# A change to a kernel

A Trainium2 kernel in raw Bass. Each change is traced through the code before it is run; then its result is given, and at the end why.

## The inputs

From the reference program:

~~~python
D_MODEL = 1024
BATCH = 1
SEQ = 256
DEPTH = 2
CHUNK = 64
D_PLE = 256
N_EVEN = (DEPTH + 1) // 2
N_ODD = DEPTH // 2
D_FF = 2816
A_HEADS = 8
A_KV_HEADS = 2
A_GROUP = A_HEADS // A_KV_HEADS
A_HEAD_DIM = 64
A_WIDTH = A_HEADS * A_HEAD_DIM
A_KV_WIDTH = A_KV_HEADS * A_HEAD_DIM
A_WINDOW = 128
A_PREV_CHUNKS = A_WINDOW // CHUNK
B_WIDTH = 512
B_BLOCKS = 8
B_BLOCK = B_WIDTH // B_BLOCKS
B_CONV = 4
RG_C = 8.0
AB_PROJ = A_WIDTH + 2 * A_KV_WIDTH + 2 * B_WIDTH
C_HEADS = 8
C_HEAD_DIM = 128
C_WIDTH = C_HEADS * C_HEAD_DIM
C_CONV = 4
C_PROJ = 4 * C_WIDTH + 2 * C_HEADS
DN_ALPHA = (2.0 * DEPTH) ** 0.25
DN_BETA = (8.0 * DEPTH) ** -0.25
LN_EPS = 1e-5
NORM_EPS = 1e-6
NEG = -1e30
GRID_W = 64
CTX_LEN = 256
HEAD_DIM = 64
A_GROUP_2 = A_HEADS // A_KV_HEADS
B_HEADS = 8
NA_ROWS = 8
NA_COLS = 16
Q_BLOCK = 128
ROPE_THETA = 10000.0
MLA_HEADS = 16
MLA_Q_LORA = 768
MLA_KV_LORA = 256
MLA_NOPE_DIM = 64
MLA_ROPE_DIM = 32
MLA_V_DIM = 64
CONV_WIDTH = 3
N_MOD = 6
EPS = 1e-6
def setup_inputs(seed=0):
    out = dict(first_inputs(seed))
    for name, value in second_inputs(seed + 1).items():
        if name != "x":
            out[name + "_2"] = value
    return out
def setup_inputs(seed=0):
    import zlib
    import numpy as np
    out = dict(_drawn_inputs(seed))
    spreads = {}
    factors = {'ple_bg': 8.0,
     'a_sinks': 8.0,
     'b_conv_b': 5.25,
     'b_ba': 8.0,
     'b_bx': 8.0,
     'c_norm_g': 8.0,
     'ctx_2': 5.83,
     'l0_q_gain_2': 8.0,
     'l0_k_gain_2': 8.0,
     'l0_rpb_2': 27.446,
     'l0_ln1_b_2': 2.795,
     'l0_conv_b_2': 8.0,
     'l0_ln2_b_2': 2.795,
     'l1_cq_gain_2': 8.0,
     'l1_ckv_gain_2': 8.0,
     'l1_w_uq_2': 5.629,
     'l1_ln1_b_2': 2.929,
     'l1_conv_b_2': 36.611,
     'l1_ln2_b_2': 2.867}
    for name, (base, spread) in spreads.items():
        noise = np.random.default_rng([zlib.crc32(name.encode()), seed]).standard_normal(out[name].shape)
        drawn = base * np.exp(spread * noise) if base else spread * noise
        out[name] = jnp.asarray(drawn.astype(out[name].dtype))
    for name, factor in factors.items():
        out[name] = (out[name] * factor).astype(out[name].dtype)
    return out
~~~

## The kernel

This version passes the check below. Parts that the changes do not touch are left out, as marked.

~~~python
from contextlib import ExitStack
import numpy as np
import concourse.bass as bass
from concourse import mybir
F32 = mybir.dt.float32
F32R = mybir.dt.float32r
ACT = mybir.ActivationFunctionType
ALU = mybir.AluOpType
AX = mybir.AxisListType
P = 128
D = 1024
KC = D // P
T = 256
F = 2816
NT = F // P
NPAIR = NT // 2
# ... lines 17 to 24 left out
STREAM = [
    ("ffn1_0", 3 * NPAIR), ("ab_in", 7), ("alibi", 2), ("ab_out", 4), ("ffn2_0", 3 * NPAIR),
    ("ple_p_0", 1), ("ple_g_0", 4),
    ("ffn1_1", 3 * NPAIR), ("c_g", 1), ("c_k", 4), ("c_v", 4), ("c_q", 4), ("c_z", 4), ("c_out", 4), ("ffn2_1", 3 * NPAIR),
    ("ple_p_1", 1), ("ple_g_1", 4),
    ("ada", 32), ("l0_in", 9), ("rpb", 2), ("l0_out", 4),
    ("l0_ffn", 4 * NPAIR + 6), ("l1_in", 5), ("l1_uq", 6), ("l1_ukv", 2), ("l1_out", 4), ("l1_ffn", 3 * NPAIR),
# ... lines 32 to 38 left out
PARAMS = (
# ... lines 40 to 45 left out
    + [(f"l{i}_cw", 3 * NT) for i in range(2)] + [(f"l{i}_cb", NT) for i in range(2)]
# ... lines 47 to 62 left out
RING = 5
SECTIONS = ([("ffn1_0", 33), ("ab_in", 7), ("alibi", 2), ("ab_out", 4), ("ffn2_0", 33), ("ple_p_0", 1), ("ple_g_0", 4), ("ffn1_1", 33),
             ("c_k", 1), ("c_g", 1), ("c_k", 3), ("c_v", 4), ("c_q", 4), ("c_z", 4), ("c_out", 4), ("ffn2_1", 33), ("ple_p_1", 1),
             ("ple_g_1", 4), ("l0_in", 9), ("rpb", 2), ("l0_out", 4), ("l0_ffn", 56),
             ("l1_in", 5), ("l1_uq", 6), ("l1_ukv", 2), ("l1_out", 4), ("l1_ffn", 33)])
ADA_PAIRS = range(2, 10)
FFNS = ["ffn1_0", "ffn2_0", "ffn1_1", "ffn2_1", "l0", "l1"]
RAW = {"ab_in": {6: 3}, "ple_p_0": {0: 8}, "c_g": {0: 1}, "ple_p_1": {0: 8},
       "l0_in": {0: 2, 1: 2, 2: 2, 3: 2, 4: 2, 5: 2, 6: 2, 7: 4, 8: 0}, "l0_out": {0: 10, 1: 2, 2: 2, 3: 2},
       "l1_in": {0: 2, 1: 2, 2: 2, 3: 2, 4: 1}, "l1_uq": dict.fromkeys(range(6), 2), "l1_ukv": {0: 8, 1: 8},
       "l1_out": dict.fromkeys(range(4), 2)}
SPLIT = {"ab_in": [0, 1, 2, 3, 4, 5], "ab_out": [0, 1, 2, 3], "ple_g_0": [0, 1, 2, 3], "ple_g_1": [0, 1, 2, 3],
         **{name: [0, 1, 2, 3] for name in ("c_k", "c_v", "c_q", "c_z", "c_out")}}
LOADS = []
FREED = []
FIRST = {}
AT = {}
ADA_AT = []
TILES = []
TAKEN = []
TILE0 = {}
RAW0 = {}
BUF = []
PREV = []
def _plan():
    raw = ffn = proj = 0
    for name, count in SECTIONS:
        n0 = len(LOADS)
        if name == "l0_ffn":
            FIRST["l0"], TILE0["l0"] = n0, len(TILES)
            t0, load = len(TILES), n0
            for k in range(NPAIR):
                slots, down = [load, load + 1], load + 2
                LOADS.extend(ROW[name] + r for r in (2 * k, 2 * k + 1, 2 * NPAIR + k, 3 * NPAIR + k))
                FREED.extend(("wl", t0 + 5 * k + 3 + j) for j in range(2))
                ADA_AT.extend((down, load + 3))
                FREED.extend(("ada", len(ADA_AT) - 1 + j) for j in range(2))
                load += 4
                for half in range(2):
# ... lines 102 to 110 stand in the diff
                        LOADS.append(ROW[name] + 4 * NPAIR + k // 2)
# ... lines 112 to 120 stand in the diff
        if count == 3 * NPAIR:
            key, at = FFNS[ffn], []
            FIRST[key], TILE0[key] = n0, len(TILES)
            for j in range(count):
                at.append(len(LOADS))
                LOADS.append(ROW[name] + j)
                FREED.append(("wl", TILE0[key] + 6 * (j // 3) + (2, 5, 6)[j % 3]))
                if ffn < 4 and j % 3 == 2 and j // 3 in ADA_PAIRS:
                    LOADS.append(ROW["ada"] + len(ADA_AT))
                    ADA_AT.append(len(LOADS) - 1)
                    FREED.append(("ada", len(ADA_AT)))
            for t in range(NT):
                for k in range(3):
                    TILES.append((at[3 * (t // 2) + (2 if k == 2 else t % 2)], k == 2, t % 2 if k == 2 else k))
                    TAKEN.append(("dn", NT * min(ffn, 4) + t + 1) if k == 2 else ("gu", NT * ffn + t + 1))
            ffn += 1
            continue
        j0 = sum(1 for section, _ in AT if section == name)
        if j0 == 0:
            FIRST[name] = n0
            TILE0[name], RAW0[name] = len(TILES), raw
        for j in range(j0, j0 + count):
            AT[name, j] = n0 + j - j0
            LOADS.append(ROW[name] + j)
            if j in SPLIT.get(name, ()):
                for half in range(2):
                    proj += 1
                    TILES.append((AT[name, j], name == "ab_out", half))
                    TAKEN.append(("pj", proj))
                FREED.append(("wl", len(TILES)))
            elif name in ("alibi", "rpb"):
                FREED.append(("scored", 2 * (j + 1) if name == "alibi" else 12 + 4 * (j + 1)))
            else:
                raw += RAW[name][j]
                FREED.append(("raw", raw))
    first, last, both = TILE0["c_k"], TILE0["c_out"] + 8, TILE0["l0"]
    turn = {"ffn1_1": 0, "ffn2_1": 4, "l1": 0}
    gate = TILE0["ple_g_1"]
    for i in range(len(TILES)):
        name = max((k for k in reversed(TILE0) if TILE0[k] <= i), key=TILE0.get)
        if name == "ple_g_1":
            BUF.append((4, 5, 2, 3, 4, 5, 0, 1)[i - gate])
        elif first <= i < last:
            BUF.append((i - first) % 4)
        elif both <= i < both + 7 * NPAIR:
            BUF.append((i - both) % 4)
        else:
            BUF.append((i - TILE0[name] + turn[name]) % NB if name in turn else i % NB)
        PREV.append(max((j for j in range(i) if BUF[j] == BUF[i]), default=None))
# ... lines 170 to 205 left out
def build_program(nc, wstream, params, consts, xin, cin, pin, wab, crow, out):
    with ExitStack() as top:
# ... lines 208 to 238 left out
        PT_ = put("PT_", [2, 2, T])
# ... lines 240 to 269 left out
        high_part, low_part = sem("high_part_done"), sem("low_part_done")
        proj_done, raw_done = sem("proj_tile_done"), sem("raw_tile_done")
        gate_up_done, down_done = sem("gate_up_done"), sem("down_done")
        ada_done, in_cond = sem("ada_slot_done"), [sem("in_cond_x"), sem("in_cond_ctx")]
# ... lines 274 to 296 left out
        signal = {"wl": low_part, "pj": proj_done, "gu": gate_up_done, "dn": down_done, "ada": ada_done,
# ... lines 298 to 310 left out
        def tile_of(i):
            n, down, half = TILES[i]
            if down:
# ... lines 314 to 318 left out
        def act_high(i):
            act.wait_ge(*loaded(TILES[i][0]))
            if PREV[i] is not None:
                name, value = TAKEN[PREV[i]]
                act.wait_ge(signal[name], value)
# ... lines 324 to 328 left out
        def act_high_half(i, h):
# ... lines 330 to 332 left out
            else:
                act.wait_ge(*loaded(TILES[i][0]))
# ... lines 335 to 377 left out
        def tile_done(i):
            name, value = TAKEN[i]
            return signal[name], value
        def act_cond(j):
            act.dma_start(cond[j][:, :], crow[:, j, :]).then_inc(in_cond[j], 16)
        def act_cond_silu(j, load):
            act.wait_ge(in_cond[j], 16 * load)
# ... lines 385 to 402 left out
        def dve_ada_x(k, u):
            a = 4 * len(ADA_PAIRS) + 2 * k + (u > 0)
            block = 16 + 3 * k + u
            if u == 1:
                dve.wait_ge(*loaded(ADA_AT[a]))
            if block < 48:
                done = dve_ada(a, (1, 0, 1)[u], 1, block, 0)
                if u != 1 or block == 47:
                    done.then_inc(ada_done, 1)
# ... lines 412 to 673 left out
        def pe_ffn(f, name):
# ... lines 675 to 701 left out
            def down(t):
                pe.wait_ge(low_part, i0 + 3 * t + 3)
                pe.wait_ge(hidden_low, NT * f + t + 1)
                for o in range(KC):
                    mm = three(ps[:, o // 2, (o % 2) * T:(o % 2 + 1) * T], i0 + 3 * t + 2, hh[:, t % 2, :],
                               hl[:, t % 2, :], o, start=(t == 0 and o % 2 == 0))
                    if t == NT - 1 and o in (1, 3, 5):
# ... lines 709 to 712 left out
            down(0)
            for t in range(2, NT):
                gate_up(t)
                down(t - 1)
            down(NT - 1)
        def act_ffn(f, name, src, conv=None, ahead=0, after=()):
            i0 = TILE0[name]
            if f:
                act.wait_ge(gate_up_done, NT * f)
# ... lines 722 to 733 left out
            def hidden(t):
                n, k, gate = NT * f + t, t % 4, ps[:, 4 + t % 4, 0:T]
# ... lines 736 to 738 left out
                else:
                    v = NT * (f - 4) + t
                    act.activation(cg[:, k, :], gate, ACT.Identity, scale=pcol(f"l{conv}_cw", NT + t),
# ... lines 742 to 746 left out
            def residual(part):
# ... lines 748 to 750 left out
                elif src is None:
                    act_residual_of_gained(name, c0, c1)
                elif part:
# ... lines 754 to 758 left out
            for t in range(1, NT):
                if t + 1 < NT:
# ... lines 761 to 766 left out
                if t + 1 < NT:
# ... lines 768 to 776 left out
        def dve_ffn(f, name, src, coef, conv=None, ahead=0, after=(), beside=None):
# ... lines 778 to 786 left out
            def hidden(t):
                n, k = NT * f + t, t % 4
                gate, up = ps[:, 4 + k, 0:T], ps[:, 4 + k, T:2 * T]
                if conv is not None:
                    v = NT * (f - 4) + t
# ... lines 792 to 795 left out
                    dve.scalar_tensor_tensor(cg[:, k, 0:T - 1], gate[:, 1:T], pcol(f"l{conv}_cw", 2 * NT + t),
# ... lines 797 to 806 left out
            for t in range(1, NT):
                if t + 1 < NT:
# ... lines 809 to 814 left out
                if t + 1 < NT:
# ... lines 816 to 821 left out
            for c in range(KC):
                if c % 2 == 0:
                    dve.wait_ge(*((down_bank, 3 * min(f, 4) + c // 2 + 1) if c < 6 else
                                  (down_done, NT * (min(f, 4) + 1))))
# ... lines 826 to 1008 left out
        def pe_mixer_ab():
            t0 = TILE0["ab_in"]
            def bank(u):
                if 4 <= u < 12:
                    pe.wait_ge(ab_out_v, u - 3)
                elif u >= 12:
# ... lines 1015 to 1048 left out
        def act_mixer_ab():
# ... lines 1050 to 1054 left out
            for t in range(12):
# ... lines 1056 to 1062 left out
                if t >= 8:
                    act.wait_ge(*tile_done(t0 + t))
# ... lines 1065 to 1106 left out
        def dve_mixer_ab():
# ... lines 1108 to 1114 left out
            def convolve(t):
                xt = ab_xb[:, t, :]
                vdone(dve.tensor_scalar(xt, ab_bx[:, t, 0:T], pcol("b_cw", t), pcol("b_cb", t), ALU.mult, ALU.add))
                for tap in range(1, 4):
                    s = dve.scalar_tensor_tensor(xt, ab_bx[:, t, tap:tap + T], pcol("b_cw", tap * 4 + t), xt,
                                                 ALU.mult, ALU.add)
                    if tap < 3:
                        vdone(s)
                    elif t == 3:
                        s.then_inc(*lru_v("conv"))
                    else:
                        vdone(s)
            dve.memset(ab_bx[:, :, 0:3], 0.0)
            z, bg = ab_y[:, 4:8, :], ab_bg[:, :, :]
            for t in range(12):
# ... lines 1130 to 1135 left out
                if t < 8:
                    dve.wait_ge(*tile_done(t0 + t))
                    dst = ab_bx[:, t, 3:T + 3] if t < 4 else ab_bg[:, t - 4, :]
                    dve.tensor_copy(dst, row(t % 4)).then_inc(ab_out_v, 1)
                if 4 <= t < 8:
                    convolve(t - 4)
# ... lines 1142 to 1189 left out
            for c in range(KC):
                if c % 2 == 0:
                    dve.wait_ge(*((ab_bank, c // 2 + 1) if c < 6 else tile_done(t1 + 7)))
# ... lines 1193 to 1196 left out
        def dve_add_branch(section, name, t, coef, half=0):
            if t == 0:
                dve.wait_ge(z_scaled, ZIN[{"l0_1x": "even", "l0_1c": "even", "l1_1": "odd"}.get(name, name)])
            if section in SPLIT:
                dve.wait_ge(*tile_done(TILE0[section] + t))
# ... lines 1202 to 1231 left out
        def act_ple(i):
# ... lines 1233 to 1242 left out
            for t in range(8):
                act.wait_ge(*tile_done(t0 + t))
# ... lines 1245 to 1330 left out
        S = [None, put("c_S1", [8, P], over=("big", 40960)), put("c_S2", [8, P], over=("big", 45056)),
             put("c_S3", [8, P], over=("hsc", 0))]
# ... lines 1333 to 1377 left out
        def pe_mixer_c():
            t0 = TILE0["c_k"]
            def tile(t):
                if t == 31:
                    pe.wait_ge(*c_o_a.at("ln0"))
                elif t >= 26:
                    pe.wait_ge(c_z_a, t - 25)
                elif t >= 2:
# ... lines 1386 to 1600 left out
                if t >= 4:
                    pe.wait_ge(z_done, Z0["c"] + t - 3)
                pe_tile(TILE0["c_out"] + t, t % 4, x=xo)
        def act_mixer_c():
            t0 = TILE0["c_k"]
            def tap(t):
                act.wait_ge(*tile_done(t0 + t))
                act.activation(c_tile(t), row(t % 2), ACT.Copy, scale=pcol("c_cw", 72 + c_channel(t))).then_inc(c_tap, 1)
            def silu(t):
                act.wait_ge(c_conv, t + 1)
                act.activation(c_tile(t), c_tile(t), ACT.Silu).then_inc(c_silu, 1)
            def square_k(k):
                act.wait_ge(c_silu, 2 * k + 2)
                act.activation(flat(c_ksq, k), flat(c_k, k), ACT.Square).then_inc(c_squared, 1)
            def copied(name, dst, bank):
                for g in G2:
                    act.wait_ge(*c_inv_p.at((name, g)))
                    act.activation(dst[:, g, :, :], heads_of(4 + 2 * g + bank), ACT.Copy).then_inc(*c_inv_a((name, g)))
            def square_o(c, b):
                act.wait_ge(*c_o_p.at(f"o{c}"))
                act.activation(o_sq[:, c, :, :], heads_of(b), ACT.Square, scale=P ** -0.5).then_inc(*c_o_a(f"sq{c}"))
            def norm_o(c, b):
                act.wait_ge(*c_o_p.at(f"var{c}"))
                rn = o_sq[:, c, :, :]
                act.activation(rn, heads_of(b), ACT.Ln, bias=c_eps[:, 1:2]).then_inc(*c_o_a(f"ln{c}"))
                act.wait_ge(*c_o_a.at(f"ln{c}"))
                act.activation(rn, rn, ACT.Exp, scale=-0.5).then_inc(*c_o_a(f"rn{c}"))
            act.activation(g_alog, pcol("c_alog", 0, 8), ACT.Exp).then_inc(*c_gate_a("alog"))
            act_high(t0 + 2)
            act_high(t0 + 3)
            tap(0)
            tap(1)
            act.wait_ge(*c_gate_v.at("neg"))
            act.activation(g_e, g_e, ACT.Exp).then_inc(*c_gate_a("exp"))
            act.wait_ge(*c_gate_a.at("exp"))
            act.activation(g_e, g_e, ACT.Ln, bias=ones[:, 0:1]).then_inc(*c_gate_a("ln"))
            act_high(t0 + 4)
            act.wait_ge(*c_gate_v.at("sp"))
# ... lines 1639 to 1658 stand in the diff
                act.activation(c_eg[:, :, cs(2 + n)], heads_of(4 + 2 * n), ACT.Exp).then_inc(*c_gate_a(f"eg{2 + n}"))
            silu(0)
            silu(1)
            tap(5)
            act_high(t0 + 9)
            silu(2)
            silu(3)
            square_k(0)
            tap(6)
            act_high(t0 + 10)
            silu(4)
            square_k(1)
            silu(5)
            tap(7)
            act_high(t0 + 11)
            silu(6)
            square_k(2)
            silu(7)
            square_k(3)
            tap(8)
            act_high(t0 + 12)
            tap(9)
            act.preload_act_table_set("natural_log_exp_and_others")
            act.wait_ge(*c_gate_p.at("sum"))
            act.activation(k_log, ps[:, 7, 0:16], ACT.Ln, bias=c_eps[:, 0:1]).then_inc(*c_gate_a("log"))
            act.wait_ge(*c_gate_a.at("log"))
            act.activation(k_inv, k_log, ACT.Exp, scale=-1.0).then_inc(*c_gate_a("b2"))
            act.wait_ge(*c_gate_v.at("b2"))
            act.activation(k_inv, k_log, ACT.Exp, scale=0.5).then_inc(*c_gate_a("inv"))
            act_high(t0 + 13)
            silu(8)
            tap(10)
            act_high(t0 + 14)
            silu(9)
            silu(10)
            tap(11)
            copied("L", L, 1)
            act_high(t0 + 15)
            silu(11)
            tap(12)
# ... lines 1699 to 1702 left out
            tap(13)
# ... lines 1704 to 1706 left out
            tap(14)
# ... lines 1708 to 1710 left out
            tap(15)
# ... lines 1712 to 1714 left out
            tap(16)
            act_high(t0 + 20)
            silu(16)
            tap(17)
# ... lines 1719 to 1721 left out
            tap(18)
# ... lines 1723 to 1725 left out
            tap(19)
            act_high(t0 + 23)
            silu(19)
            tap(20)
# ... lines 1730 to 1732 left out
            tap(21)
# ... lines 1734 to 1736 left out
            tap(22)
            act_high(t0 + 26)
            silu(22)
            tap(23)
# ... lines 1741 to 1746 left out
            def z_tile(t):
                act.wait_ge(*tile_done(t0 + 24 + t))
# ... lines 1749 to 1796 left out
        def dve_mixer_c():
            t0 = TILE0["c_k"]
            def convolve(t):
                x, y = row(t % 2), c_tile(t)
                dve.wait_ge(c_tap, t + 1)
                for back in range(1, 4):
                    s = dve.scalar_tensor_tensor(y[:, back:T], x[:, 0:T - back],
                                                 pcol("c_cw", 24 * (3 - back) + c_channel(t)), y[:, back:T], ALU.mult,
                                                 ALU.add)
                    if back < 3:
                        vdone(s)
                s.then_inc(c_conv, 1)
# ... lines 1809 to 1832 left out
                    dve.tensor_tensor(V[r, QS[q], g, :], V[r, QS[q], g, :],
                                      ps[r, 5 + 2 * q, :].rearrange("p (h n) -> p h n", n=P),
                                      ALU.subtract).then_inc(*c_scan_v(("v", c, q)))
            def decayed_state(c):
                for q in G2:
                    gl = g_gl.rearrange("p (h c) -> p h c", c=4)[:, QS[q], c - 1]
                    if c == 2:
                        dve.wait_ge(c_s1, q + 1)
                    else:
                        dve.wait_ge(*c_scan_v.at(("S", c - 1, q)))
                    dve.tensor_tensor(S[c][:, QS[q], :], S[c - 1][:, QS[q], :], per_head(gl, P),
                                      ALU.mult).then_inc(*c_scan_v(("gS", c, q)))
            def state(c):
                for q in G2:
                    dve.wait_ge(*c_scan_p.at(("Kv", c - 1, q)))
                    dve.wait_ge(*c_scan_v.at(("gS", c, q)))
                    dve.tensor_tensor(S[c][:, QS[q], :], S[c][:, QS[q], :], quad_of(5 + 2 * q),
                                      ALU.add).then_inc(*c_scan_v(("S", c, q)))
            def attention(g):
                dve.wait_ge(c_att_p, g + 1)
                dve.tensor_tensor(attnT[:, g, :, :], eD[:, g, :, :], heads_of(2), ALU.mult).then_inc(c_att_v, 1)
            def decayed_q(k):
                dve.wait_ge(c_silu, 24)
                dve.tensor_tensor(flat(c_eg, k), flat(c_eg, k), flat(c_q, k), ALU.mult).then_inc(c_qg, 1)
            def scaled_o(c, b):
                dve.wait_ge(*c_o_a.at(f"rn{c}"))
                dve.tensor_tensor(c_o[:, :, cs(c)], heads_of(b), o_sq[:, c, :, :], ALU.mult).then_inc(*c_o_v(f"r{c}"))
            def gated_o(k):
                pair = flat(c_o, k)
                dve.scalar_tensor_tensor(pair, pair, pcol("c_ng"), flat(c_z, k), ALU.mult,
                                         ALU.mult).then_inc(*c_o_v(f"z{k}"))
            def o_low(k):
                dve.wait_ge(x_high, 4 * XSPLITS.index("c2") + k + 1)
                c = slice(2 * k, 2 * k + 2)
                dve.tensor_tensor(xo[:, c, 1, :], c_o[:, c, :], xo[:, c, 0, :].bitcast(F32), ALU.subtract).then_inc(x_low, 1)
            dve.memset(c_eps[:, 0:1], 1e-6)
            dve.memset(c_eps[:, 1:2], P * 1e-12).then_inc(*c_gate_v("eps"))
            dve_x("ffn1_1")
# ... lines 1871 to 1876 stand in the diff
            dve.tensor_tensor(halves_of(g_u[:, 16:32]), gates[:, :, 8:16],
# ... lines 1878 to 1884 stand in the diff
            dve.scalar_tensor_tensor(halves_of(g_g), halves_of(g_u[:, 16:32]), -1.0,
                                     g_alog.unsqueeze(1).broadcast_to([P, 2, 8]), ALU.mult, ALU.mult
                                     ).then_inc(*c_gate_v("g"))
            dve_low(t0 + 4)
            dve.wait_ge(*c_gate_v.at("g"))
            dve.tensor_tensor(E[:, :, :, :].rearrange("p a h n -> p (a h) n"), per_head(g_g, CH),
                              const("upto64").unsqueeze(1).broadcast_to([P, 16, CH]), ALU.mult).then_inc(*c_gate_v("E"))
            dve_low(t0 + 5)
            convolve(2)
            dve_low(t0 + 6)
            convolve(3)
            dve_low(t0 + 7)
            convolve(4)
            for g in G2:
                dve.wait_ge(*c_gate_a.at(f"eD{g}"))
                dve.tensor_tensor(eD[:, g, :, :], eD[:, g, :, :], wide(const("upto64")), ALU.mult
                                  ).then_inc(*c_gate_v(f"eDm{g}"))
            dve_low(t0 + 8)
            convolve(5)
            dve.wait_ge(*c_gate_a.at("eg3"))
            dve.tensor_copy(g_gl.rearrange("p (h c) -> p h c", c=4), c_eg[:, :, CH - 1:T:CH]).then_inc(*c_gate_v("gl"))
            dve_low(t0 + 9)
            convolve(6)
            dve_low(t0 + 10)
            convolve(7)
            dve_low(t0 + 11)
            convolve(8)
            dve_low(t0 + 12)
            convolve(9)
            dve.wait_ge(*c_gate_a.at("b2"))
            dve.tensor_tensor(k_b2, g_beta, k_inv, ALU.mult).then_inc(*c_gate_v("b2"))
            dve.wait_ge(*c_gate_v.at("b2"))
            dve.tensor_tensor(k_left, g_exp[:, 16:32], k_b2, ALU.mult).then_inc(*c_gate_v("left"))
            for g in G2:
                dve.tensor_tensor(eD[:, g, :, :], eD[:, g, :, :], per_head(k_b2[:, 8 * g:8 * g + 8], CH), ALU.mult
                                  ).then_inc(*c_gate_v(f"eD{g}"))
            for g in G2:
                dve.wait_ge(*c_inv_p.at(("kk", g)))
# ... lines 1923 to 1926 left out
            convolve(10)
# ... lines 1928 to 1932 left out
            convolve(11)
# ... lines 1934 to 1938 left out
            convolve(12)
# ... lines 1940 to 1944 left out
            convolve(13)
            added("Y1", 0)
            dve_low(t0 + 17)
            convolve(14)
# ... lines 1949 to 1951 left out
            convolve(15)
# ... lines 1953 to 1957 left out
            convolve(16)
# ... lines 1959 to 1961 left out
            convolve(17)
            k_tokens(2)
            dve_low(t0 + 21)
            convolve(18)
            k_tokens(3)
            dve_low(t0 + 22)
            convolve(19)
# ... lines 1969 to 1971 left out
            convolve(20)
            v_tokens(1)
            dve_low(t0 + 24)
            convolve(21)
            v_tokens(2)
            dve_low(t0 + 25)
            convolve(22)
# ... lines 1979 to 1981 left out
            convolve(23)
# ... lines 1983 to 2027 left out
            for t in range(8):
# ... lines 2029 to 2033 left out
                elif t + 2 < 8:
# ... lines 2035 to 2061 left out
        def act_slot_high(s):
# ... lines 2063 to 2067 left out
            elif s >= 2 and s != 6:
# ... lines 2069 to 2259 left out
        def dve_even_mixer():
# ... lines 2261 to 2266 left out
                dve.wait_ge(e_rs_a, u + 1)
                dst, tile, rn = E_Q[u](), ps[:, E_BANK[u], :], e_rn[:, u % 2, :]
                if u < 4:
                    vdone(dve.scalar_tensor_tensor(dst, tile, pcol("q_gain"), rn, ALU.mult, ALU.mult))
                    dve.tensor_scalar(dst, dst, 0.125, None, ALU.mult).then_inc(e_norm_v, 1)
                else:
                    dve.scalar_tensor_tensor(dst, tile, pcol("k_gain"), rn, ALU.mult, ALU.mult).then_inc(e_norm_v, 1)
                if u in (0, 2):
                    dve_slot_low(2 + u // 2)
            dve.wait_ge(e_norm_v, 5)
            dve_slot_low(4)
            dve_slot_low(5)
            for t in range(5):
                if t == 2:
                    dve_slot_low(6)
                elif t == 4:
                    dve_slot_low(7)
                    dve_slot_low(8)
                dve.wait_ge(e_rot_p, t + 1)
                if t:
                    dve.wait_ge(e_rope_v, t)
                dve_rope(E_Q[t]()[:, 0:T], ps[:, 4 + t % 2, 0:T], const("cosA"), const("sinA"), e_tmp[:, :], e_rope_v)
            dve_ln_columns(((0, "l0_ln1g", "l0_ln1b", 0, 3), (1, "l0_ln2g", "l0_ln2b", 1, 0)), slice(0, 2))
            idle = lambda: None
            def y_low(j, q):
                c = slice(2 * q, 2 * q + 2)
                dve.wait_ge(e_y_high, 4 * j + q + 1)
                dve.tensor_tensor(e_yl[:, j, c, :], e_y[:, j, c, :], e_yh[:, j, c, :].bitcast(F32),
                                  ALU.subtract).then_inc(e_y_low, 1)
            dve_attention(att_e, att_f, beside=[idle] * 19 + [lambda: dve_slot_low(9), lambda: dve_slot_low(10), idle]
                          + [lambda q=q: y_low(0, q) for q in range(4)])
            dve_slot_low(11)
            dve_slot_low(12)
            for q in range(4):
                y_low(1, q)
        fh, fl = put("fh", [2, 2, T], F32R, ("big", 65536)), put("fl", [2, 2, T], F32R, ("PT_", 0))
        fsg, fcg = put("fsg", [2, 2, T], over=("hsc", 0)), put("fcg", [2, 2, T], over=("hsc", 4096))
# ... lines 2304 to 2315 stand in the diff
                pe.matmul(out, fwh[:, w, c, :], hi, start=start, stop=False, skip_group_check=True)
                pe.matmul(out, fwl[:, w, c, :], hi, start=False, stop=False, skip_group_check=True)
                return pe.matmul(out, fwh[:, w, c, :], lo, start=False, stop=True, skip_group_check=True)
            def gate_up_tile(t, k):
                return F0 + 5 * (t // 2) + 2 * (t % 2) + k
            def gate_or_up(t, k, j=None):
                b, i = 4 + 2 * (t % 2) + k, gate_up_tile(t, k)
                out, x = (ps[:, b, :], slice(0, 2)) if j is None else (ps[:, b, j * T:(j + 1) * T], j)
                pe.wait_ge(low_part, i + 1)
                for c in range(KC):
# ... lines 2326 to 2332 stand in the diff
                    mm = three(ps[:, o, :], i, 4 * (t % 2) + o, fh[:, t % 2, :, :], fl[:, t % 2, :, :], start=(t == 0))
                if t % 2:
                    mm.then_inc(proj_done, 1)
# ... lines 2336 to 2342 stand in the diff
                for o in range(4):
                    for u in range(2):
                        mm = three(ps[:, 4 + 2 * j + o // 2, (o % 2) * T:(o % 2 + 1) * T], i, 4 * u + o,
                                   hi[:, u, :], lo[:, u, :],
                                   start=(k == 0 and u == 0 and o % 2 == 0))
                    if k == NPAIR - 1 and o == 1:
                        mm.then_inc(f_bank, 1)
                mm.then_inc(proj_done, 1)
            pe.wait_ge(*x_split("l0_x"))
            gate_or_up(0, 0, 0)
            pe_mean("l0_1c")
            gate_or_up(0, 1, 0)
            gate_or_up(1, 0, 0)
            pe_variance("l0_1c")
            gate_or_up(1, 1, 0)
            for c in range(KC):
                if c % 2 == 0:
                    pe.wait_ge(x_low, x_parts("l0_c") + c // 2 + 1)
                for k in range(2):
                    mm = three(ps[:, 4 + k, T:2 * T], gate_up_tile(0, k), c, xc[:, 1, c, 0, :], xc[:, 1, c, 1, :],
                               start=(c == 0))
            mm.then_inc(gate_up_done, 1)
            gate_or_up(1, 0, 1)
            gate_or_up(1, 1, 1).then_inc(gate_up_done, 1)
            down(0)
            for t in range(2, NT):
# ... lines 2369 to 2376 stand in the diff
                if k == 0:
                    pe_mean("l0_2x")
                if k == 4:
                    pe_variance("l0_2x")
        def act_both_ffn():
            act.wait_ge(raw_done, RAW0["l0_out"] + 8)
            act_high(F0)
            for q in range(4):
                act_square("l0_1x", q)
            act.preload_act_table_set("natural_log_exp_and_others")
            act_high(F0 + 1)
            act.wait_ge(ln_cols_made, 1)
            act_factor("l0_1x")
            for c in range(KC):
                act_x_high("l0_1x", c)
            act_residual("l0_1x")
            act.wait_ge(raw_done, RAW0["l0_out"] + 16)
            act_high(F0 + 2)
            act_high(F0 + 3)
            for q in range(4):
                act_square("l0_1c", q)
            act_factor("l0_1c")
            for c in range(KC):
                act_x_high("l0_1c", c)
            def hidden(t, ahead=()):
                k, n = t % 2, G0 + t
                act.wait_ge(gate_up_done, n + 1)
                act.activation(fcg[:, k, :, :], ps[:, 4 + 2 * k, :].rearrange("p (j n) -> p j n", j=2), ACT.Identity,
# ... lines 2405 to 2410 stand in the diff
                act.wait_ge(hidden_done, n + 1)
# ... lines 2412 to 2421 stand in the diff
            hidden(0, [F0 + 4])
            act_high(F0 + 5)
            hidden(1)
            act_residual("l0_1c")
            act_high(F0 + 6)
            act_high(F0 + 7)
            for t in range(2, NT):
                hidden(t)
                i = F0 + 5 * (t // 2)
                if t % 2 == 0:
                    act_high(i + 3)
                    act_high(i + 4)
                    act_high(i + 5)
                elif t < NT - 1:
# ... lines 2436 to 2446 stand in the diff
                if m + 2 < 2 * NPAIR:
                    act_high(B0 + m + 2)
                k = m - NPAIR
                if k in (1, 2):
                    act_square("l0_2x", 2 * k - 2)
                    act_square("l0_2x", 2 * k - 1)
                if k == 5:
                    act_factor("l0_2x")
                if 6 <= k < 10:
                    act_modulated("l0_2x", 2 * (k - 6))
                    act_modulated("l0_2x", 2 * (k - 6) + 1)
            act_residual("l0_2x")
        def act_modulated(name, c):
            g, b = ln_cols(name, c)
            act.wait_ge(z_normed, 4 * LN_LATE.index(name) + c // 2 + 1)
            act.activation(H[:, ln_half(name), c, :], Z[:, ln_half(name), c, :], ACT.Identity, scale=g,
                           bias=b).then_inc(h_made, 1)
        def dve_last_branch(j, o):
            y = ps[:, o, j * T:(j + 1) * T] if o < 4 else ps[:, 4 + 2 * j + (o - 4) // 2, (o % 2) * T:(o % 2 + 1) * T]
            z = Z[:, j, o, :]
            dve.scalar_tensor_tensor(z, y, MOD[:, 0, 40 + o, j:j + 1], z, ALU.mult, ALU.add).then_inc(z_done, 1)
        def dve_both_ffn():
            def branch(j, t):
                name = ("l0_1x", "l0_1c")[j]
                dve_add_branch("l0_out", name, t, MOD[:, 0, 16 + t, j:j + 1], j)
                if t % 2:
                    dve_pair(name, t // 2)
            dve.wait_ge(ln_cols_made, 1)
            for t in range(8):
                branch(0, t)
            dve_low(F0)
            for q in range(4):
                dve_centre("l0_1x", q)
            branch(1, 0)
            for q in range(4):
                dve_square_pair("l0_1x", q)
            branch(1, 1)
            dve_low(F0 + 1)
            branch(1, 2)
            dve_scaled("l0_1x", 0)
            dve_scaled("l0_1x", 1)
            dve_modulated_low("l0_1x", 0)
            branch(1, 3)
            dve_scaled("l0_1x", 2)
            dve_modulated_low("l0_1x", 1)
            branch(1, 4)
            dve_scaled("l0_1x", 3)
            dve_modulated_low("l0_1x", 2)
            branch(1, 5)
            dve_modulated_low("l0_1x", 3)
            branch(1, 6)
            branch(1, 7)
            dve_layer_norm("l0_1c", (F0 + 2, F0 + 3))
            def hidden(t, ahead=()):
                k, n = t % 2, G0 + t
                gate, up = (ps[:, 4 + 2 * k + u, :].rearrange("p (j n) -> p j n", j=2) for u in range(2))
                dve.wait_ge(conv_mid, t + 1)
                dve.scalar_tensor_tensor(fcg[:, k, :, 1:T], gate[:, :, 0:T - 1], pcol("l0_cw", t), fcg[:, k, :, 1:T],
                                         ALU.mult, ALU.add).then_inc(conv_side, 1)
                dve.wait_ge(conv_side, 2 * t + 1)
                dve.scalar_tensor_tensor(fcg[:, k, :, 0:T - 1], gate[:, :, 1:T], pcol("l0_cw", 2 * NT + t),
# ... lines 2508 to 2513 stand in the diff
                dve.wait_ge(hidden_high, n + 1)
                dve.tensor_tensor(fl[:, k, :, :], buf[:, at, :, :], fh[:, k, :, :].bitcast(F32),
                                  ALU.subtract).then_inc(hidden_low, 1)
            def last_low(m):
                j, k = divmod(m, NPAIR)
                buf, at = hidden_of(2 * k)
                hi, lo = last_parts(m)
                dve.wait_ge(f_high, m + 1)
                dve.tensor_tensor(lo, buf[:, at:at + 2, j, :], hi.bitcast(F32), ALU.subtract).then_inc(f_low, 1)
            hidden(0, [F0 + 4])
            dve_low(F0 + 5)
            hidden(1)
            dve_low(F0 + 6)
            dve_low(F0 + 7)
            for u in range(3):
                dve_ada_x(0, u)
            for t in range(2, NT):
                hidden(t)
                i = F0 + 5 * (t // 2)
# ... lines 2533 to 2540 stand in the diff
                        dve_low(i + 7)
# ... lines 2542 to 2554 stand in the diff
                    dve_low(B0 + m + 2)
                if m == 7:
                    dve_plus_bias(1, slice(16, 48), slice(0, 1), (4,))
                    dve.wait_ge(mod_ready, 4)
                    dve_ln_columns(((2, "l1_ln1g", "l1_ln1b", 1, 3),), slice(0, 1))
                if m <= 4:
                    for o in (0, 1) if m % 2 else (2, 3):
                        dve_last_branch((m - 1) // 2, o)
                if m in (5, 6):
                    dve_pair("l0_2x", m - 5, z + 2 * (m - 4))
                k = m - NPAIR
                if k == 0:
                    dve.wait_ge(f_bank, 1)
                    dve_last_branch(0, 4)
                    dve_last_branch(0, 5)
                    dve_pair("l0_2x", 2, z + 10)
                    dve.wait_ge(*tile_done(B0 + NPAIR - 1))
                    dve_last_branch(0, 6)
                    dve_last_branch(0, 7)
                    dve_pair("l0_2x", 3, z + 12)
                if k in (1, 2):
                    dve_centre("l0_2x", 2 * k - 2)
                    dve_centre("l0_2x", 2 * k - 1)
                if k in (3, 4):
                    dve_square_pair("l0_2x", 2 * k - 6)
                    dve_square_pair("l0_2x", 2 * k - 5)
                if 6 <= k < 10:
                    dve_scaled("l0_2x", k - 6)
            dve_pair("l0_2c", 0, z + 6)
            dve_pair("l0_2c", 1, z + 8)
            dve.wait_ge(f_bank, 2)
            dve_last_branch(1, 4)
            dve_last_branch(1, 5)
            dve_pair("l0_2c", 2, z + 14)
            dve.wait_ge(*tile_done(B0 + 2 * NPAIR - 1))
            dve_last_branch(1, 6)
            dve_last_branch(1, 7)
# ... lines 2592 to 2633 left out
        def act_m_high(s):
# ... lines 2635 to 2637 left out
            elif 4 <= s < 8:
                act.wait_ge(*raw_tile("l1_uq", 2 * (s - 4) + 1))
            elif s == 8:
                act.wait_ge(*raw_tile("l1_uq", 11))
            elif s == 9:
                act.wait_ge(*raw_tile("l1_ukv", 15))
            elif s >= 10:
# ... lines 2645 to 2975 left out
        def sp_program():
# ... lines 2977 to 2982 left out
            for n, r in enumerate(LOADS):
                if n == 0:
                    continue
                if n >= RING:
                    name, value = FREED[n - RING]
                    sp.wait_ge(signal[name], value)
# ... lines 2989 to 3007 left out
def _ffn_slots(dst, wg, wu, wd):
    for p in range(NPAIR):
# ... lines 3010 to 3013 left out
def _both_ffn_slots(dst, wg, wu, wd):
    for p in range(NPAIR):
# ... lines 3016 to 3018 left out
    for t in range(NT):
        dst[2 * NPAIR + t // 2][:, (t % 2) * 512:(t % 2 + 1) * 512] = wd[t * P:(t + 1) * P, 0:512]
        dst[4 * NPAIR + t // 4][:, (t % 4) * 512:(t % 4 + 1) * 512] = wd[t * P:(t + 1) * P, 512:]
# ... lines 3022 to 3072 left out
def _layout(x):
# ... lines 3074 to 3086 left out
    for n in range(32):
        k, u = divmod(n, 3)
        at = (1, 0, 1)[u]
        rows("l0_ffn")[(2 + (u > 0)) * NPAIR + k][:, at * D:(at + 1) * D] = blocks[64 + n]
# ... lines 3091 to 3143 left out
    for which, name in enumerate(("b_wa", "b_wx")):
# ... lines 3145 to 3161 left out
~~~

## The check

Each version is built for the chip and then run in the instruction-level simulator with its race detector on. The run must end, and the outputs must be finite and agree with the reference within bounds. A version can fail by a data race, a semaphore race, a deadlock, NaN or inf, wrong values, a read of memory that it has not written, or a refusal by the build. The simulator fills memory that was never written with NaN and refuses most reads of bytes that still belong to an earlier tile.

## Change 1, to the kernel above

~~~diff
--- before.py
+++ after.py
@@ -102,9 +102,10 @@
                     for j in range(2):
                         TILES.append((slots[j], False, half))
                         TAKEN.append(("gu", NT * ffn + 2 * k + half + 1))
-                proj += 1
-                TILES.append((down, True, 0))
-                TAKEN.append(("pj", proj))
+                for n in (load, down) if k == NPAIR - 1 else (down,):
+                    proj += 1
+                    TILES.append((n, True, 0))
+                    TAKEN.append(("pj", proj))
             for j in range(2):
                 for k in range(NPAIR):
                     if k % 2 == 0:
@@ -112,9 +113,10 @@
                         FREED.append(("wl", t0 + (5 + j) * NPAIR + min(k + 1, NPAIR - 1) + 1))
                         down = load
                         load += 1
-                    proj += 1
-                    TILES.append((down, True, k % 2))
-                    TAKEN.append(("pj", proj))
+                    if j + k:
+                        proj += 1
+                        TILES.append((down, True, k % 2))
+                        TAKEN.append(("pj", proj))
             assert load == len(LOADS) == n0 + count
             ffn += 1
             continue
@@ -1639,20 +1641,20 @@
             act.activation(g_beta, g_u[:, 0:16], ACT.Exp, scale=-1.0).then_inc(*c_gate_a("beta"))
             act_high(t0 + 5)
             act.wait_ge(*x_normed("ffn1_1"))
+            tap(2)
             act_scale("c")
             act.wait_ge(*c_gate_p.at("cum"))
             act.activation(g_exp, ps[:, 5, 0:32], ACT.Exp).then_inc(*c_gate_a("cols"))
-            tap(2)
             act_high(t0 + 6)
+            tap(3)
             for g in G2:
                 act.wait_ge(*c_gate_p.at(f"D{g}"))
                 act.activation(eD[:, g, :, :], heads_of(4 + 2 * g), ACT.Exp).then_inc(*c_gate_a(f"eD{g}"))
-            tap(3)
             act_high(t0 + 7)
+            tap(4)
             for n in range(2):
                 act.wait_ge(*c_gate_p.at(f"eg{n}"))
                 act.activation(c_eg[:, :, cs(n)], heads_of(5 + 2 * n), ACT.Exp).then_inc(*c_gate_a(f"eg{n}"))
-            tap(4)
             act_high(t0 + 8)
             for n in range(2):
                 act.wait_ge(*c_gate_p.at(f"eg{2 + n}"))
@@ -1871,6 +1873,7 @@
             dve_low(t0 + 2)
             convolve(0)
             dve_low(t0 + 3)
+            convolve(1)
             gates = ps[:, 4, 0:32].rearrange("p (a k) -> p a k", a=2)
             dve.wait_ge(*raw_tile("c_g", 0))
             dve.tensor_scalar(halves_of(g_u[:, 0:16]), gates[:, :, 0:8], -1.0, None, ALU.mult).then_inc(*c_gate_v("b"))
@@ -1878,7 +1881,6 @@
                               pcol("c_dt", 0, 8).unsqueeze(1).broadcast_to([P, 2, 8]), ALU.add).then_inc(*c_gate_v("a"))
             dve.wait_ge(*c_gate_v.at("a"))
             dve.scalar_tensor_tensor(g_e, g_u, -1.0, g_u, ALU.mult, ALU.min).then_inc(*c_gate_v("neg"))
-            convolve(1)
             dve.wait_ge(*c_gate_a.at("ln"))
             dve.scalar_tensor_tensor(g_u, g_u, 0.0, g_e, ALU.max, ALU.add).then_inc(*c_gate_v("sp"))
             dve.wait_ge(*c_gate_v.at("sp"))
@@ -2304,12 +2306,13 @@
         f_hidden = [put(f"f_hidden{k}", [n, 2, T], over=(b, at)) for k, (n, b, at) in enumerate(
             ((6, "free", 0), (8, "big", 16384), (8, "big", 49152)))]
         fh2, fl2 = put("fh2", [2, 2, T], F32R, ("XH", 0)), put("fl2", [2, 2, T], F32R, ("XH", 4096))
-        last_parts = lambda m: (b[:, m % 2, :, :] for b in ((fh, fl) if m % 4 < 2 else (fh2, fl2)))
+        last_parts = lambda m: (b[:, m % 2, :, :] for b in ((fh2, fl2) if m % 4 < 2 else (fh, fl)))
         f_high, f_low, f_bank, f_down20 = sem("f_high"), sem("f_low"), sem("f_bank_done"), sem("f_down20_done")
         def hidden_of(t):
             return (f_hidden[0], t) if t < 6 else (f_hidden[1], t - 6) if t < 14 else (f_hidden[2], t - 14)
         F0, G0 = TILE0["l0"], NT * FFNS.index("l0")
         B0 = F0 + 5 * NPAIR
+        last_tile = lambda m: B0 + m if m else B0 - 1
         def pe_both_ffn():
             def three(out, i, c, hi, lo, start):
                 w = BUF[i]
@@ -2326,7 +2329,7 @@
                     mm = three(out, i, c, xc[:, x, c, 0, :], xc[:, x, c, 1, :], start=(c == 0))
                 return mm
             def down(t):
-                i = F0 + 5 * (t // 2) + 4
+                i = F0 + 5 * (t // 2) + 4 if t < NT - 2 else B0
                 pe.wait_ge(low_part, i + 1)
                 pe.wait_ge(hidden_low, G0 + t + 1)
                 for o in range(4):
@@ -2336,7 +2339,7 @@
                 elif t == NT - 2:
                     mm.then_inc(f_down20, 1)
             def last_down(j, k):
-                i = B0 + NPAIR * j + k
+                i = last_tile(NPAIR * j + k)
                 hi, lo = last_parts(NPAIR * j + k)
                 pe.wait_ge(low_part, i + 1)
                 pe.wait_ge(f_low, NPAIR * j + k + 1)
@@ -2369,8 +2372,9 @@
                 gate_or_up(t, 0)
                 gate_or_up(t, 1).then_inc(gate_up_done, 1)
                 down(t - 1)
+            last_down(0, 0)
             down(NT - 1)
-            for k in range(NPAIR):
+            for k in range(1, NPAIR):
                 last_down(0, k)
             for k in range(NPAIR):
                 last_down(1, k)
@@ -2405,6 +2409,8 @@
                                scale=pcol("l0_cw", NT + t), bias=pcol("l0_cb", t)).then_inc(conv_mid, 1)
                 for i in ahead:
                     act_high(i)
+                if t == NT - 1:
+                    last_high(0)
                 act.wait_ge(conv_side, 2 * t + 2)
                 act.activation(fsg[:, k, :, :], fcg[:, k, :, :], ACT.Silu).then_inc(silu_done, 1)
                 buf, at = hidden_of(t)
@@ -2412,10 +2418,10 @@
                 act.activation(fh[:, k, :, :], buf[:, at, :, :], ACT.Copy).then_inc(hidden_high, 1)
             def last_high(m):
                 j, k = divmod(m, NPAIR)
-                if m == 0:
+                if m == 2:
                     act.wait_ge(f_down20, 1)
-                elif m == 1 or m >= 4:
-                    name, value = TAKEN[F0 + 5 * NPAIR - 1 if m == 1 else B0 + m - 4]
+                elif m >= 3:
+                    name, value = TAKEN[B0 if m == 3 else last_tile(m - 4)]
                     act.wait_ge(signal[name], value)
                 buf, at = hidden_of(2 * k)
                 act.activation(next(last_parts(m)), buf[:, at:at + 2, j, :], ACT.Copy).then_inc(f_high, 1)
@@ -2436,11 +2442,10 @@
                     act_high(i + 6)
                     act_high(i + 7)
             act.preload_act_table_set("natural_log_exp_and_others")
-            last_high(0)
             act_high(B0 + 1)
             last_high(1)
+            last_high(2)
             act_high(B0 + 2)
-            last_high(2)
             for m in range(1, 2 * NPAIR):
                 if m + 2 < 2 * NPAIR:
                     last_high(m + 2)
@@ -2508,6 +2513,8 @@
                                          fcg[:, k, :, 0:T - 1], ALU.mult, ALU.add).then_inc(conv_side, 1)
                 for i in ahead:
                     dve_low(i)
+                if t == NT - 1:
+                    last_low(0)
                 buf, at = hidden_of(t)
                 dve.wait_ge(silu_done, n + 1)
                 dve.tensor_tensor(buf[:, at, :, :], fsg[:, k, :, :], up, ALU.mult).then_inc(hidden_done, 1)
@@ -2533,8 +2540,11 @@
                 if t % 2 == 0:
                     dve_low(i + 3)
                     dve_low(i + 4)
-                    dve_ada_x(t // 2, 0)
+                    if t < NT - 2:
+                        dve_ada_x(t // 2, 0)
                     dve_low(i + 5)
+                    if t == NT - 2:
+                        dve_ada_x(t // 2, 0)
                 else:
                     if t < NT - 1:
                         dve_low(i + 6)
@@ -2542,13 +2552,12 @@
                     dve_ada_x(t // 2, 1)
                     dve_ada_x(t // 2, 2)
             z = Z0["l0_2"]
-            last_low(0)
             dve_low(B0 + 1)
             last_low(1)
+            last_low(2)
             dve_low(B0 + 2)
-            last_low(2)
             dve.wait_ge(z_scaled, ZIN["l0_c"])
-            dve.wait_ge(*tile_done(B0 - 1))
+            dve.wait_ge(*tile_done(B0))
             for m in range(1, 2 * NPAIR):
                 if m + 2 < 2 * NPAIR:
                     last_low(m + 2)
~~~

### Trace

1. Hunks in diff order.
 - `_plan` k loop: for k = 10 two tiles, `(load, True, 0)` then `(down, True, 0)`.
 - `_plan` second loop: the tile for j = k = 0 is dropped.
 - `act_mixer_c`: `tap(2)`, `tap(3)`, `tap(4)` each move ahead of a group of gate reads.
 - `dve_mixer_c`: `convolve(1)` moves ahead of the gate arithmetic.
 - Definitions: `last_parts` swaps `fh/fl` (big 65536, PT_) with `fh2/fl2` (XH 0 and 4096); `last_tile` is new.
 - `pe_both_ffn`: `down(20)` and `down(21)` use tile B0; `last_down(0, 0)` uses B0-1 and runs before `down(21)`.
 - ACT: `last_high(0)` goes inside `hidden(21)`; waits are renumbered; `last_high(2)` moves up.
 - DVE: `last_low(0)` goes inside `hidden(21)`; `dve_ada_x(10, 0)` follows `dve_low(i + 5)`; the wait becomes `tile_done(B0)`.

2. Tile table. With n0 the first load, k = 10 has loads n0+40..43, down = n0+42. `load += 4` precedes the append, so `load` = n0+44, the first load of the last section. Tiles F0+50..53 are gate/up, F0+54 = (n0+44, half 0), F0+55 = B0 = (n0+42, half 0). In the second loop j = k = 0 still appends the load and sets `down` = n0+44, and k = 1 appends B0+1 = (n0+44, half 1). The total stays 77, so `both + 7 * NPAIR` still holds. `last_tile(0)` = B0-1 and `down(20/21)` = B0 name the right rows.

3. Does `proj_done` still match TAKEN? Call the count for tile 54 p; tile 55 has p+1. PE issues `down(20)` (no proj increment, only `f_down20`), `last_down(0,0)` (p), `down(21)` (p+1), `last_down(0,1)` (p+2). Matmuls complete in program order according to the Trainium skill's TensorE page, so the counts match.

4. Weight buffers, `(i - both) % 4`. `act_high(54)` follows tile 50 and `act_high(55)` tile 51, both taken at gate/up 20. Tiles 56 and 57 follow 52 and 53, taken at gate/up 21. Tile 58 follows 54 (p), tile 59 follows 55 (p+1). Every PREV wait names the actual last user.

5. Ring. Tile 54 now needs load n0+44 one tile sooner. It waits on FREED[n0+39] = ("ada", 52), met by `dve_ada_x(9, 2)` at t = 19. That DVE code needs `act_high` 51 and 52, issued by ACT at t = 19, before `act_high(54)` at t = 20. No cycle. Its free count ("wl", t0+57) covers tiles through 56, the last user. Load n0+47 overwrites n0+42 after ("ada", 53).

6. Is ("ada", 53) still proof that the down weights were split? `dve_ada_x` for u = 0 has no load wait of its own; it leans on the low step before it. At t = 20 the order is `dve_low(53)`, `dve_low(54)`, `dve_low(55)`, `dve_ada_x(10, 0)`. The call follows the split of B0, which is n0+42. Leaving the old order would have broken this; the `t == NT - 2` branch closes it. `dve_ada_x(10, 1)` waits for its own load and, with block 47, increments to 54.

7. `last_high(0)` now writes `fh2[:, 0]` over XH while the FFN is ending. Can PE still be reading `xc`? The ACT `hidden(21)` first waits `gate_up_done, n + 1`, raised by the last matmul of `gate_or_up(21, 1)`; no gate/up follows. `last_low(0)` writes `fl2` after `f_high` 1, so it inherits this. Slot 1, for m = 1, is free for the same reason. The data, `hidden_of(0)` tiles 0 and 1, were finished long before.

8. Reuse of parts. m = 2 writes `fh[:, 0]`, last read by `down(20)`: the wait is `f_down20`. m = 3 writes `fh[:, 1]`, last read by `down(21)`: the wait is TAKEN[B0]. m = 4 reuses `fh2[:, 0]` after m = 0: `last_tile(0)` = B0-1. m = 5 waits B0+1, m = 21 waits B0+17. The low halves follow through `f_high`. These all close.

9. PSUM. `last_down(0,0)` writes banks 4 and 5, which held gate/up 20. Its wait is `f_low, 1`, raised by a DVE instruction behind all of DVE `hidden(20)`; the ACT bank 4 read is behind `conv_mid`, which DVE waited for. DVE and ACT still read banks 6 and 7 for t = 21, different banks. `start` falls on o = 0 and o = 2, once per bank, so the other half of each bank overwrites on cleared bits and later k add. `down(21)` adds in banks 0..3, untouched between.

10. Cycle around `hidden(21)`: ACT does `conv_mid`, `last_high(0)`, then waits `conv_side`. DVE needs `conv_mid` for both side taps, then `f_high` 1, already issued by ACT. ACT then has `conv_side` 44 and gives `silu_done`. PE waits `f_low` 1, then `hidden_low`. No cycle. The order of `f_high` and `f_low` counts stays 0, 1, 2, 3. Both closures are defined before the first call of `hidden`.

11. DVE tail: `tile_done(B0)` is p+1, the end of `down(21)`, right for banks 0..3. `tile_done(B0 + NPAIR - 1)` and `tile_done(B0 + 2 * NPAIR - 1)` still name m = 10 and m = 21. `last_low(2)` before `dve_low(B0 + 2)` needs only `f_down20`, and ACT also has `last_high(2)` before `act_high(B0 + 2)`.

12. The last users changed: m = 20 and 21 now read XH, where `fh/fl` served before. Could the next layer write XH too early on ACT? Formerly m = 18 and 19 read XH, and no printed ACT wait covers those either, so a later guard must exist. Whether it covers m = 21 stands in omitted lines. DVE does wait for `tile_done(B0 + 21)`.

13. Mixer C, DVE. `convolve(1)` waits `c_tap` 2, from `tap(1)`, which ACT issues before its wait on "neg". No cycle. `g_u` and `g_e` keep their waits on "a" and "ln"; `convolve` touches only rows and c tiles. `c_conv` order stays 0, 1, 2.

14. Mixer C, ACT. The tap order is still 0..5, so `c_tap` counts hold. `tap(2)` needs PE tile 2, whose weights and `convolve(0)` precede. `tap(3)` needs `convolve(1)`, now earlier. `tap(4)` needs `convolve(2)`, which sits in DVE after "E" and before its first `eD` wait. `act_high(t0+6)`, `(t0+7)` and `(t0+8)` wait for tiles 2, 3 and 4. A deadlock would need PE to place tile 2 behind work needing `act_scale` or "cols", tile 3 behind "eD", or tile 4 behind "eg0/1"; the PE lines are omitted. No printed line shows such an order.

15. Weighing. No printed line yields a fault. The riskiest new access is the early write of `fh2` over XH, closed by `act.wait_ge(gate_up_done, n + 1)` in `hidden(21)`. Remaining doubts are the PE order in mixer C and the next layer's first write of XH, both unseen. The forecast is a pass.

Verdict before the run: it passes the check (chance of passing: 77 in 100).

### Result

The version passed the check.

## Why change 1 passed

A near version failed with a data race:

~~~text
RaceCondition: Single-core race (core 0)
WRITE(ring_49) without proper synchronization with prior op READ(ring_49) which is DVE instruction #1611, but this WRITE is only synchronized with DVE instructions through #1610. The current op is SDMA packets on HWDGE queue of SP (qSPDynamicHW) engines 0,1,2,3,4,5,6,7,8,9,10,11,12,13,14,15 (#275 on engine 0).
Prior Instruction I-23104 : DVE TensorTensor wait:S[high_part_done]>=396 out=[dt.float32r@fwl_64_set+3072:[[4096, 128], [1, 1024]]] in=[dt.float32@ring_49_set:[[10240, 128], [1, 1024]], dt.float32@fwh_63_set+3072:[[4096, 128], [1, 1024]]] op=AluOpType.subtract  update:S[low_part_done]++1
[cut]
~~~

From that version to this one:

~~~diff
--- before.py
+++ after.py
@@ -2541,6 +2541,9 @@
                     dve_low(i + 3)
                     dve_low(i + 4)
-                    dve_ada_x(t // 2, 0)
+                    if t < NT - 2:
+                        dve_ada_x(t // 2, 0)
                     dve_low(i + 5)
+                    if t == NT - 2:
+                        dve_ada_x(t // 2, 0)
                 else:
                     if t < NT - 1:
~~~

The easiest place to break is the freeing of the ring slot that holds the last down weights. With n0 the first load of the section, load n0+42 carries `FREED` = ("ada", 53). Load n0+47, five later, may overwrite it once `ada_done` reaches 53, which `dve_ada_x(10, 0)` raises.

Before the change the down tile was F0+54, so `dve_low(i + 4)` read the slot ahead of that increment. Now `for n in (load, down)` gives F0+54 to load n0+44 and B0 = F0+55 to n0+42, so its reader is `dve_low(i + 5)`. The branch `if t == NT - 2:` puts `dve_ada_x` after it.

The near version called `dve_ada_x` first. Its message shows an SP load overwriting the ring slot read by a DVE subtract, #1611, with the write ordered only through #1610. The output at `fwl` + 3072 in a row of 4096 is buffer 3 of 4, which is `BUF` of F0+55, since 55 % 4 = 3. The differing lines are only this call's place. The deciding rule comes from the code: a free count must be raised after the slot's last reader. The message confirms it.

The early XH writes, the part swap and the earlier taps are covered by `gate_up_done`, `f_down20` and `last_tile`, and by unchanged counts.

On a chip. No chip run of this version is shown, and a pass in the simulator leaves that open.

The trace in hindsight. The forecast was right. Step 6 decided it: it found that `dve_ada_x(10, 0)` has no load wait of its own, that its increment frees n0+42, and that the old order "would have broken this", which the near run bears out. Steps 2 and 5 supplied the tile and load numbers. 

Step 12 rested on left-out lines and inferred that "a later guard must exist"; step 14 rested on the omitted PE order in mixer C. The pass settles both for the simulator only.

To carry over. When a change reassigns which tile reads a loaded buffer, find the semaphore count that frees that buffer and check that the instruction raising it still comes after the new last reader, above all when it is an unrelated instruction sharing the load.
